# A change to a kernel

A Trainium2 kernel in Tile. Each change is traced through the code before it is run; then its result is given, and at the end why.

## The inputs

From the reference program:

~~~python
D_MODEL = 1024
BATCH = 1
SEQ = 1024
DEPTH = 1
HG_HEADS = 4
HG_DK = 128
HG_DV = 128
HG_CHUNK = 64
HG_QK_WIDTH = HG_HEADS * HG_DK
HG_V_WIDTH = HG_HEADS * HG_DV
ATT_Q_HEADS = 8
ATT_KV_HEADS = 2
ATT_GROUP = ATT_Q_HEADS // ATT_KV_HEADS
ATT_HEAD_DIM = 64
ATT_Q_WIDTH = ATT_Q_HEADS * ATT_HEAD_DIM
ATT_KV_WIDTH = ATT_KV_HEADS * ATT_HEAD_DIM
WINDOW = 128
ATT_BLOCK = 128
PROJ_SIZES = (HG_QK_WIDTH, HG_QK_WIDTH, HG_V_WIDTH, HG_V_WIDTH,
              ATT_Q_WIDTH, ATT_KV_WIDTH, ATT_KV_WIDTH, D_MODEL, D_MODEL)
PROJ_WIDTH = sum(PROJ_SIZES)
N_GROUPS = 4
EXPERTS_PER_GROUP = 8
N_EXPERTS = N_GROUPS * EXPERTS_PER_GROUP
TOP_K_IN_GROUP = 2
D_EXPERT = 512
MOE_BLOCK = 256
DN_ALPHA = (2.0 * DEPTH) ** 0.25
DN_BETA = (8.0 * DEPTH) ** -0.25
LN_EPS = 1e-5
RMS_EPS = 1e-6
NEG_INF = -1e30
kernel_name = "hybrid_hgrn2_swa_hiermoe_deepnorm"
_drawn_inputs = setup_inputs
def setup_inputs(seed: int = 0) -> dict:
    key = jax.random.key(seed)
    ks = jax.random.split(key, 20)
    n = jax.random.normal
    f32 = jnp.float32
    L = DEPTH
    return {
        "x": n(ks[0], (BATCH, SEQ, D_MODEL), f32),
        "lb_logits": 0.1 * n(ks[1], (DEPTH + 1, HG_QK_WIDTH), f32),
        "w_in": n(ks[2], (L, D_MODEL, PROJ_WIDTH), f32) * D_MODEL ** -0.5,
        "hg_norm_w": 1.0 + 0.02 * n(ks[3], (L, HG_DV), f32),
        "sinks": 0.5 * n(ks[4], (L, ATT_Q_HEADS), f32),
        "w_branch_a": n(ks[5], (L, HG_V_WIDTH, D_MODEL), f32) * HG_V_WIDTH ** -0.5,
        "w_branch_b": n(ks[6], (L, ATT_Q_WIDTH, D_MODEL), f32) * ATT_Q_WIDTH ** -0.5,
        "w_out": n(ks[7], (L, D_MODEL, D_MODEL), f32) * (D_MODEL ** -0.5 * DN_BETA),
        "ln1_g": 1.0 + 0.02 * n(ks[8], (L, D_MODEL), f32),
        "ln1_b": 0.02 * n(ks[9], (L, D_MODEL), f32),
        "router_group_w": n(ks[10], (L, D_MODEL, N_GROUPS), f32) * D_MODEL ** -0.5,
        "router_group_b": 0.01 * n(ks[11], (L, N_GROUPS), f32),
        "router_expert_w": n(ks[12], (L, D_MODEL, N_EXPERTS), f32) * D_MODEL ** -0.5,
        "router_expert_b": 0.01 * n(ks[13], (L, N_EXPERTS), f32),
        "w_exp_gate": n(ks[14], (L, N_EXPERTS, D_MODEL, D_EXPERT), f32) * D_MODEL ** -0.5,
        "w_exp_up": n(ks[15], (L, N_EXPERTS, D_MODEL, D_EXPERT), f32) * D_MODEL ** -0.5,
        "w_exp_down": n(ks[16], (L, N_EXPERTS, D_EXPERT, D_MODEL), f32) * (D_EXPERT ** -0.5 * DN_BETA),
        "ln2_g": 1.0 + 0.02 * n(ks[17], (L, D_MODEL), f32),
        "ln2_b": 0.02 * n(ks[18], (L, D_MODEL), f32),
    }
def setup_inputs(seed=0):
    import zlib
    import numpy as np
    out = dict(_drawn_inputs(seed))
    spreads = {}
    factors = {'lb_logits': 7.395,
     'hg_norm_w': 22.478,
     'sinks': 19.7,
     'router_group_b': 25.445,
     'router_expert_b': 5.706,
     'ln2_g': 8.265,
     'ln2_b': 8.349}
    for name, (base, spread) in spreads.items():
        noise = np.random.default_rng([zlib.crc32(name.encode()), seed]).standard_normal(out[name].shape)
        drawn = base * np.exp(spread * noise) if base else spread * noise
        out[name] = __import__('jax').numpy.asarray(drawn.astype(out[name].dtype))
    for name, factor in factors.items():
        out[name] = (out[name] * factor).astype(out[name].dtype)
    return out
~~~

## The kernel

This version passes the check below. Parts that the changes do not touch are left out, as marked.

~~~python
import numpy as np
import concourse.bass as bass
import concourse.tile as tile
from concourse import mybir
F32 = mybir.dt.float32
F32R = mybir.dt.float32r
I32 = mybir.dt.int32
AF = mybir.ActivationFunctionType
ALU = mybir.AluOpType
AX = mybir.AxisListType
PSUM = bass.MemoryType.PSUM
DRAM = bass.MemoryType.DRAM
T = 1024
D = 1024
NE = 32
# ... lines 16 to 20 left out
LAST = (7, 15, 23, 31)
ORDER = tuple(e for e in range(NE) if e not in LAST) + LAST
RUNS = [slice(b, b + 32) for b in range(0, 128, 32)]
LEVELS = (64, 32, 16, 8, 4, 2, 1)
def constants():
# ... lines 26 to 33 left out
    parts["slot"] = np.tile(np.arange(128)[None, :], (128, 1))
# ... lines 35 to 42 left out
    where, at, arrays = {}, 0, []
    for k, a in parts.items():
# ... lines 45 to 47 left out
        arrays.append(a)
# ... lines 49 to 51 left out
class Builder:
    S2 = {"ob", "as", "aph", "apl", "ach", "acl", "oT", "hq", "hk", "hl", "hv", "hg", "hkd", "hkT", "hqb", "hst", "hE", "hS", "hsq", "ho",
          "rxT", "rlT", "hh", "hth", "htl"}
    NQ = 18
    NX = 9
    NRAW = 14
    LA = 3
# ... lines 59 to 61 left out
    def tile(self, shape, dt, tag, bufs, name=None):
# ... lines 63 to 69 left out
    def q8(self, shape, dt=F32, name="q8"):
        return self.tile(shape, dt, "q8", self.NQ, name)
    def q4(self, shape, pair, dt=F32):
        if pair in self.pairs:
            t = self.pairs.pop(pair)[:, 1024:2048]
# ... lines 75 to 119 left out
    def setup(self):
        nc, a = self.nc, self.a
        nc.scalar.preload_act_table_set("natural_log_exp_and_others")
        self.const = self.tile([128, NCORE], F32, "base", 1, "const")
        self.mhalf = self.tile([128, 8], F32, "base", 1, "mhalf")
# ... lines 125 to 127 left out
        self.zd = dr.tile([T, D], F32, name="zd")
# ... lines 129 to 151 left out
    def split_x(self, half, raws):
        self.xh.append([])
        self.xl.append([])
        for raw in raws:
            h, l = self.halved(raw)
            self.xh[half].append(h)
            self.xl[half].append(l)
# ... lines 159 to 198 left out
    def weave(main, filler, total, start=0.0):
        fed, t = 0.0, 0.0
        for i, fn in enumerate(main):
# ... lines 202 to 204 left out
            fn()
        while t is not None:
            t = next(filler, None)
    def att_proj(self):
# ... lines 209 to 212 left out
        x0.append(self.load_x(0, 1))
        raw.append(self.wload_half(2048, 1))
# ... lines 215 to 226 left out
        def first():
            w, xs = [], self.split_x(0, x0)
            gens = [self.proj_T(w, ct, 0) for ct in range(2)]
            for j in range(4):
                next(xs)
                if j % 2 == 0:
                    w.append(self.wsplit_half(raw[j // 2]))
# ... lines 234 to 239 left out
        w = first()
# ... lines 241 to 252 left out
        for half in range(2):
# ... lines 254 to 259 left out
            vts.append(vt)
# ... lines 261 to 266 left out
    def attention(self):
        nc = self.nc
        lo, hi = slice(0, 64), slice(64, 128)
        V = {}
# ... lines 271 to 321 left out
        def turn(n, g):
            s = V.pop(("s", n, g))
# ... lines 324 to 336 left out
        def values(n, g):
            o_ps = self.bank("pa", (128, 4, 128))
            todo = [(b, p) for b, parts in V.pop(("p", n, g)) for p in parts]
            for j in range(2):
                for k, (b, p) in enumerate(todo):
                    nc.tensor.matmul(o_ps[:, 2 * j:2 * j + 2], self.av[:, b, j], p[:, 2 * j:2 * j + 2],
                                     start=k == 0, stop=k == len(todo) - 1)
# ... lines 344 to 349 left out
            if g:
                self.store_T(V.pop(("o", n)), self.obd, n)
# ... lines 352 to 358 left out
        return [fn for _, fn in sorted(groups, key=lambda t: t[0])]
# ... lines 360 to 383 left out
        self.nw = self.tile([128, 128], F32, "base", 1, "nw")
        nc.sync.dma_start(self.nw, a["norm_w"].partition_broadcast(128))
    def stream(self):
# ... lines 387 to 389 left out
        raws = [self.wload(cols.pop(0)), self.wload(cols.pop(0))]
        w = self.wsplit(raws.pop(0))
        for p in plan:
# ... lines 393 to 397 left out
            w = self.wsplit(raws.pop(0)) if raws else None
            if cols:
                raws.append(self.wload(cols.pop(0)))
# ... lines 401 to 455 left out
    def hgrn(self):
        nc = self.nc
        mm = nc.tensor.matmul
        V = {}
# ... lines 460 to 469 left out
        def load(n):
            t0 = slice(n * 128, n * 128 + 128)
            for nm, src in (("hl", self.hl[:, :, t0]), ("hk", self.hk[:, :, t0]), ("hq", self.hq[:, :, t0]),
                            ("hv", self.hv[t0].rearrange("p (h k) -> p h k", h=4)),
                            ("hg", self.hg[t0].rearrange("p (h k) -> p h k", h=4))):
                V[nm, n] = self.tile([128, 4, 128], F32, nm, 2)
                nc.sync.dma_start(V[nm, n], src)
# ... lines 477 to 503 left out
        def level(n, h, pp, shift):
            e, st = V.pop(("e", n, h)), V["st", n]
# ... lines 506 to 513 left out
            def post():
# ... lines 515 to 521 left out
            return post
# ... lines 523 to 527 left out
        def levels(n, hs):
# ... lines 529 to 531 left out
            for post in posts:
                post()
# ... lines 534 to 553 left out
        def state(n):
            kd, v, ebl = V.pop(("kd", n)), V["hv", n], V["d", n][2]
# ... lines 556 to 566 left out
        def output(n):
            st, v, qb, gt = V.pop(("st", n)), V["hv", n], V["d", n][1], V["hg", n]
# ... lines 569 to 582 left out
        def out(n):
            self.out_T(V.pop(("o", n)).rearrange("p h d -> p (h d)"), self.oad, n, "pb")
        none = lambda: None
        groups = []
        for n in range(8):
            at = 4 * n
            groups += [(at, lambda n=n: (prep_diag(n), prep_levels(n, (1, 2))), lambda n=n: levels(n, (1, 2))),
                       (at + 1, lambda n=n: prep_levels(n, (4, 8)), lambda n=n: levels(n, (4, 8))),
                       (at + 2, lambda n=n: (n < 7 and load(n + 1), prep_levels(n, (16, 32))), lambda n=n: levels(n, (16, 32))),
# ... lines 592 to 595 left out
        load(0)
# ... lines 597 to 608 left out
    def mixing_loads(self):
# ... lines 610 to 623 left out
        def load_gates(half, jt):
            self.gates[jt] = []
            for b in range(2):
                g = self.st2()
                nc.sync.dma_start(g, self.gated[8 * b + jt, :, half * 512:half * 512 + 512])
                self.gates[jt].append(g)
        return load_wab, load_o, load_gates
    def at(self, b, fn, first=False):
        d = self.stages.setdefault(b, [])
        d.insert(0 if first else len(d), fn)
    def halves(self, dst, key, raw, eng=None):
        dst[key] = self.halved(raw, eng)
    def mixing_start(self):
        load_wab, load_o, load_gates = self.loads = self.mixing_loads()
        def first():
            for j in range(4):
                load_o(-2, 0, "ba"[j // 2], j % 2)
        def second():
            for fn in self.stages.pop(-2):
                fn()
# ... lines 644 to 646 left out
        def third():
            for fn in self.stages.pop(-2):
                fn()
            load_wab(2, 1)
        return first, second, third
    def mixing(self):
# ... lines 653 to 668 left out
        wo, xr, mg, u, before = {}, {}, {}, {}, {}
        wab, ot, gates, stages, halves = self.wab, self.ot, self.gates, self.stages, self.halves
        load_wab, load_o, load_gates = self.loads
        def at(d, b, fn):
            d.setdefault(b, []).append(fn)
# ... lines 674 to 681 left out
        def branch(half, jt):
            pss = []
            h, l = wab.pop(jt)
            for b, nm in enumerate("ab"):
# ... lines 686 to 689 left out
                pss.append(ps)
# ... lines 691 to 694 left out
            def post():
                ga, gb = gates.pop(jt)
# ... lines 697 to 701 left out
            return post
        def project(b, i, c):
# ... lines 704 to 713 left out
            def post():
# ... lines 715 to 721 left out
            return post
        def norm(b, i, t, mv):
            for c in range(2):
                self.scale(t, mv, g1, b1, c)
            self.at(b + 2 * (i < 7), lambda: store(i, t))
# ... lines 727 to 729 left out
            for n, d in enumerate(batch[1]):
                fn = self.batch[n]
                if n < 2:
                    self.at(b + d, lambda fn=fn: fn(i, t))
                elif i == batch[0][-1]:
                    self.late_stages.setdefault(b + d, []).append(fn)
        def store(i, t):
            for d in (self.x1d, self.zd):
                nc.sync.dma_start(d[i * 128:i * 128 + 128, :], t)
        main = []
        for half in range(2):
            b0 = 16 * half
            for jt in range(8):
                main.append(lambda b, half=half, jt=jt: branch(half, jt))
# ... lines 744 to 747 left out
            for i in range(4 * half, 4 * half + 4):
                bi = b0 + 8 + 2 * (i % 4)
                for c in range(2):
                    main.append(lambda b, i=i, c=c: project(b, i, c))
# ... lines 752 to 757 left out
        for b in range(24, 31):
            if b != 27:
                at(before, b, lambda b: self.fetch())
        at(before, 6, lambda b: constants())
        tick, gen = 0, None
        while tick < 2 * len(main) or stages or self.late_stages:
            post = None
            if tick < 2 * len(main):
                if tick % 2 == 0:
                    for fn in before.pop(tick // 2, []):
                        fn(tick // 2)
                    gen = main[tick // 2](tick // 2)
                    next(gen)
                else:
                    post = self.run(gen)
            due = stages.get(tick, [])
            while due:
                due.pop(0)()
            stages.pop(tick, None)
            if post:
                post()
            for fn in self.late_stages.pop(tick, []):
                fn()
            self.warm(self.WARM.get(tick, 0))
            tick += 1
            if tick >= 2 * len(main) - 1:
                for _ in range(2 if tick < 2 * len(main) + 1 else 1):
                    self.fetch(True)
# ... lines 786 to 799 left out
    def small(self, n, nm, bufs=1):
        return self.tile([128] + (list(n) if isinstance(n, tuple) else [n]), F32, "r" + nm, bufs)
    BATCHES = ((0, 1), (4, 5, 6, 10, 14)), ((2, 3), (4, 5, 6, 10, 14)), ((4, 5), (2, 3, 4, 6, 7)), ((6, 7), (1, 2, 2, 3, 4))
    def router(self, batch):
        nc, vec, t = self.nc, self.nc.vector, self.small
        V = {}
# ... lines 806 to 808 left out
        def turn(i, x1):
            V["xT", i] = []
            for j in range(2):
# ... lines 812 to 816 left out
                V["xT", i].append(xT)
        def logits(i, _):
            lg = self.pa[0:36, 0:128]
            for j, xT in enumerate(V.pop(("xT", i))):
# ... lines 821 to 831 left out
        def choose():
# ... lines 833 to 847 left out
            for j in range(2):
                ms.append(first_max(em, 32, "ab"[j], eid[:, :, j:j + 1]))
# ... lines 850 to 857 left out
            sums = [self.asum]
            for k in range(n):
                new = t(32, "sum", 6)
                if sums[-1] is None:
                    vec.tensor_copy(new, asg[:, k])
                else:
                    vec.tensor_add(new, sums[-1], asg[:, k])
                sums.append(new)
            self.asum = sums[-1]
            vec.tensor_reduce(gs, ge, axis=AX.X, op=ALU.add)
            V["r"] = asg, oh, sums, gs, d
        def place():
            asg, oh, sums, gs, d = V["r"]
            b0 = batch[0]
            rk = self.pa[:, 288:288 + 32 * n].rearrange("p (n c) -> p n c", n=n)
            for k in range(n):
                nc.tensor.matmul(rk[:, k], self.c("lt"), asg[:, k], start=True, stop=sums[k] is None)
                if sums[k] is not None:
                    nc.tensor.matmul(rk[:, k], self.c("ones"), sums[k], start=False, stop=True)
            wt = self.wt[:, b0:b0 + n]
            pay = self.x4([128, n, 2, 2, 32], F32, "rpay")
            for k in range(n):
                vec.tensor_scalar(pay[:, k, :, 0], oh[:, k], self.c("tok")[:, b0 + k:b0 + k + 1], None, op0=ALU.mult)
            den = t((n, 1), "den")
            vec.tensor_scalar(den, d, ALPHA, ALPHA, op0=ALU.mult, op1=ALU.add)
            vec.tensor_mul(den, den, gs)
            vec.reciprocal(wt[:, :, 0:1], den)
            vec.tensor_mul(wt[:, :, 1:2], wt[:, :, 0:1], d)
            rr = t((n, 2, 32), "rr", 1)
            for j in range(2):
                vec.tensor_mul(rr[:, :, j], oh[:, :, j], rk)
            vec.tensor_reduce(self.rank[:, b0:b0 + n], rr, axis=AX.X, op=ALU.add)
            at = self.x4([128, n, 2, 128], F32, "rat")
            for k in range(n):
                for j in range(2):
                    vec.tensor_scalar(pay[:, k, j, 1], oh[:, k, j], wt[:, k, j:j + 1], None, op0=ALU.mult)
            for k in range(n):
                for j in range(2):
                    vec.tensor_scalar(at[:, k, j], self.c("slot"), self.rank[:, b0 + k, j:j + 1], None, op0=ALU.is_equal)
            V["t"] = at, pay
        def enter():
            at, pay = V["t"]
            for k in range(n):
                for j in range(2):
                    nc.tensor.matmul(self.table, at[:, k, j], pay[:, k, j].rearrange("p c e -> p (c e)"),
                                     start=batch[k] + j == 0, stop=batch[k] == 7 and j == 1)
        return turn, logits, choose, place, enter
    def slots(self):
        nc = self.nc
        self.xg = [self.x4(name=f"xg{i}") for i in range(2)]
        for t in self.xg:
            nc.gpsimd.memset(t, 0.0)
        self.gi = self.tile([128, 32], I32, "base", 1, "gi")
        self.tw = self.tile([128, 32], F32, "base", 1, "tw")
        nc.vector.tensor_scalar(self.gi, self.table[:, 0:32], FAR, None, op0=ALU.add)
        nc.vector.tensor_copy(self.tw, self.table[:, 32:64])
        for e in range(2):
            self.gather(e)
        self.V = {}
        for i in range(self.LA):
            self.halve(i)
        cn = self.pa[:, 416:448]
        nc.tensor.matmul(cn, self.c("ones"), self.asum, start=True, stop=True)
        mx = self.tile([128, 1], F32, "cmx", 1)
        nc.vector.tensor_reduce(mx, cn, axis=AX.X, op=ALU.max)
        self.most = self.tile([128, 1], I32, "base", 1, "cmi")
        nc.vector.tensor_copy(self.most, mx)
        self.warm(20)
    def column(self, t, e):
        x = ORDER[e]
        return t[:, x:x + 1]
    def gather(self, e):
        if e < NE:
            self.gather_rows(self.xg[e % 2], self.x1d, e)
    def gather_rows(self, to, rows, e):
        self.nc.gpsimd.indirect_dma_start(to, None, rows, bass.IndirectOffsetOnAxis(ap=self.column(self.gi, e), axis=0),
                                          bounds_check=T - 1, oob_is_err=False)
    def accumulate(self, idx, y):
        self.nc.gpsimd.indirect_dma_start(self.zd, bass.IndirectOffsetOnAxis(ap=idx, axis=0), y, None,
                                          bounds_check=T - 1, oob_is_err=False, compute_op=ALU.add)
    def first_pieces(self):
        self.pieces = []
        def gu(e):
            self.pieces.extend((e, m, kp) for m in ("w_g", "w_u") for kp in range(4))
        def d(e):
            self.pieces.extend((e, "w_d", k) for k in range(4))
        gu(0)
        for e in range(NE - 1):
            gu(e + 1)
            d(e)
# ... lines 948 to 954 stand in the diff
            return
        e, m, k = self.pieces[2 * n]
        r = self.q8([128, 2, D] if m == "w_d" else [128, 4, 512], name="er")
        ins = self.nc.sync.dma_start(r, self.a[m][ORDER[e], k // 2])
        if n >= self.DEEP:
            self.after(ins, self.fetched[n - self.DEEP])
        self.fetched.append(ins)
        self.raws[n] = r
    DEEP = 4
    def after(self, ins, other, why="order"):
        D_ = mybir.DependencyInfo(mybir.DependencyClass.Sync, mybir.DependencyReason.DATA)
        self.tc.add_manual_dep(getattr(ins, "ins", ins), getattr(other, "ins", other).name, D_, reason=why)
    def turn_x(self, e):
        nc = self.nc
        if e >= NE:
            return
        x = self.xg[e % 2]
        pss = []
        for j in range(2):
            ps = self.bank("pb", (128, 4, 128))
            for k in range(4):
                nc.tensor.transpose(ps[:, k], x[:, (4 * j + k) * 128:(4 * j + k + 1) * 128], self.c("ident"))
            pss.append(ps)
        def post():
            whole = self.whole(e, "w_g")
            xh = self.x4([128, 8, 128], F32 if whole else F32R, "xh")
            xl = None if whole else self.x4([128, 8, 128], F32R, "xl")
            for j, ps in enumerate(pss):
                if whole:
                    nc.scalar.copy(xh[:, 4 * j:4 * j + 4], ps)
                else:
                    self.split(xh[:, 4 * j:4 * j + 4], xl[:, 4 * j:4 * j + 4], ps)
            self.V["x", e] = xh, xl
            self.gather(e + 2)
        return post
    def turn_h(self, e):
        nc = self.nc
        hh = self.V.pop(("h", e))
        ps = self.bank("pb", (128, 4, 128))
        for k in range(4):
            nc.tensor.transpose(ps[:, k], hh[:, k * 128:k * 128 + 128], self.c("ident"))
        def post():
            if self.whole(e, "w_d"):
                th, tl = self.tile([128, 4, 128], F32, "hth", 2), None
                nc.scalar.copy(th, ps)
            else:
                th = self.tile([128, 4, 128], F32R, "hth", 2)
                tl = self.tile([128, 4, 128], F32R, "htl", 2)
                self.split(th, tl, ps)
            self.V["hT", e] = th, tl
        return post
    def product(self, out, xh, xl, h, l, start, stop):
        if l is None:
            self.nc.tensor.matmul(out, xh, h, start=start, stop=stop)
        else:
            self.mm3(out, xh, xl, h, l, start, stop)
    def piece(self, e, m, k):
        nc = self.nc
        part = lambda t, *i: None if t is None else t[(slice(None),) + i]
        if m == "w_d":
            th, tl = self.V["hT", e]
            if k == 0:
                self.V["d", e] = self.bank("mm"), self.bank("mm")
            if e == NE - 1:
                if k < 3:
                    return None
                todo = [(c, j) for c in range(2) for j in range(4)]
            else:
                todo = [(c, k) for c in range(2)]
            for c, j in todo:
                h, l = self.V["w", e, m, j]
                cs = slice(512 * c, 512 * c + 512)
                self.product(self.V["d", e][c], th[:, j], part(tl, j), h[:, 0, cs], part(l, 0, cs), j == 0, j == 3)
            return (lambda: self.result(e)) if k == 3 else None
        h, l = self.V.pop(("w", e, m, k))
        if k == 0:
            self.V[m, e] = self.bank("mm")
        ps = self.V[m, e]
        xh, xl = self.V["x", e]
        for i in range(2):
            self.product(ps, xh[:, 2 * k + i], part(xl, 2 * k + i), h[:, i], part(l, i), k + i == 0, k == 3 and i == 1)
        if k < 3:
            return None
        def post():
            if m == "w_g":
                hh = self.tile([128, 512], F32, "hh", 2)
                nc.scalar.activation(hh, ps, AF.Silu)
                self.V["h", e] = hh
            else:
                hh = self.V["h", e]
                nc.vector.tensor_mul(hh, hh, ps)
        return post
    def result(self, e):
        nc = self.nc
        pss = self.V.pop(("d", e))
        tw = self.column(self.tw, e)
        if e >= NE - len(LAST):
            self.finish(e, pss, tw)
            return
        y = self.x4(name="y")
        for j, ps in enumerate(pss):
            nc.scalar.activation(y[:, j * 512:j * 512 + 512], ps, AF.Copy, scale=tw)
        self.accumulate(self.column(self.gi, e), y)
    def halve(self, i):
        if i >= len(self.pieces):
            return
        raw = self.raws[i // 2]
# ... lines 1062 to 1069 stand in the diff
        self.warm(6)
        post()
        self.steps = {}
        def turn(i, fn):
            post = fn()
            self.step(i + 1, post)
        at = {p: i for i, p in enumerate(self.pieces)}
        turns = {3: [lambda: self.turn_x(1)]}
        for e in range(NE):
            g = at[e, "w_u", 3] + 4
            turns.setdefault(g, []).append(lambda e=e: self.turn_h(e))
# ... lines 1081 to 1100 stand in the diff
                fn()
    def final(self, first):
        nc = self.nc
        self.zs, self.zf, self.stores = [], {}, []
        def constants():
            self.g2 = self.bcast("ln2_g", "x4")
# ... lines 1107 to 1116 stand in the diff
            nc.scalar.activation(self.x4(name="w"), self.zs[i], AF.Copy, accum_out=s)
            return s
        def store(i):
# ... lines 1120 to 1130 stand in the diff
        if s.shape[1] == 2:
            vec.tensor_scalar(m, s[:, 0:1], s[:, 1:2], -1.0 / D, op0=ALU.add, op1=ALU.mult)
        else:
            vec.tensor_scalar(m, s, -1.0 / D, None, op0=ALU.mult)
        def square():
            nc.scalar.activation(self.x4(name="w"), z, AF.Square, bias=m, accum_out=v)
        def gain():
            self.rsqrt(v, 1.0 / D, LN_EPS / ALPHA ** 2)
            vec.scalar_tensor_tensor(z, z, m, self.g2, op0=ALU.add, op1=ALU.mult)
        def shift():
            vec.scalar_tensor_tensor(z, z, v, self.b2, op0=ALU.mult, op1=ALU.add)
            then()
        for n, fn in ((1, square), (2, gain), (4, shift)):
            self.step(self.now + n, fn)
    def finish(self, e, pss, tw):
        nc = self.nc
        z, s = self.zf[e], self.tile([128, 2], F32, "fs2", 3)
        for j, ps in enumerate(pss):
            c = slice(j * 512, j * 512 + 512)
            nc.vector.scalar_tensor_tensor(z[:, c], ps, tw, z[:, c], op0=ALU.mult, op1=ALU.add, accum_out=s[:, j:j + 1])
        def write():
            ins = nc.gpsimd.indirect_dma_start(self.a["out"], bass.IndirectOffsetOnAxis(ap=self.column(self.gi, e), axis=0), z, None,
                                               bounds_check=T - 1, oob_is_err=False)
            for other in self.stores:
                self.after(ins, other)
        self.norm2(z, s, lambda: self.step(max(self.stored, self.now), write) if self.now < self.stored else write())
    def overflow(self):
        tc, nc = self.tc, self.nc
        rv = nc.values_load(self.most[0:1, 0:1], min_val=0, max_val=T, skip_runtime_bounds_check_because="counts of T tokens")
        with tc.If(rv > 128):
            with tc.For_i(128, rv, 128):
                self.next_places()
                with tc.For_i(0, NE, 1) as e:
                    self.more(e)
    def next_places(self):
        nc, vec = self.nc, self.nc.vector
        vec.tensor_scalar(self.rank, self.rank, -128.0, None, op0=ALU.add)
        tab = self.bank("tb", (128, 64))
        for i in range(8):
            for j in range(2):
                oh = self.small(32, "ooh")
                vec.tensor_scalar(oh, self.c("low"), self.eid[:, i, j:j + 1], None, op0=ALU.is_equal)
                pay = self.small((2, 32), "opay")
                vec.tensor_scalar(pay[:, 0], oh, self.c("tok")[:, i:i + 1], None, op0=ALU.mult)
                vec.tensor_scalar(pay[:, 1], oh, self.wt[:, i, j:j + 1], None, op0=ALU.mult)
                at = self.small(128, "oat", 1)
                vec.tensor_scalar(at, self.c("slot"), self.rank[:, i, j:j + 1], None, op0=ALU.is_equal)
                nc.tensor.matmul(tab, at, pay.rearrange("p c e -> p (c e)"), start=i + j == 0, stop=i == 7 and j == 1)
        out = self.small(64, "otab", 1)
        vec.tensor_scalar(out[:, 0:32], tab[:, 0:32], FAR, None, op0=ALU.add)
        vec.tensor_copy(out[:, 32:64], tab[:, 32:64])
        nc.sync.dma_start(self.tab, out)
    def more(self, e):
        nc = self.nc
        tb = self.tile([128, 2, 1], F32, "otb", 1)
        nc.sync.dma_start(tb, self.tab.rearrange("p (c e) -> p c e", c=2)[:, :, bass.ds(e, 1)])
        ix = self.tile([128, 1], I32, "oix", 1)
        nc.vector.tensor_copy(ix, tb[:, 0])
        x = self.x4()
        nc.vector.memset(x, 0.0)
        nc.gpsimd.indirect_dma_start(x, None, self.x1d, bass.IndirectOffsetOnAxis(ap=ix, axis=0),
                                     bounds_check=T - 1, oob_is_err=False)
        xT = self.x4([128, 8, 128])
        for j in range(2):
            ps = self.bank("pb", (128, 4, 128))
            for k in range(4):
                nc.tensor.transpose(ps[:, k], x[:, (4 * j + k) * 128:(4 * j + k + 1) * 128], self.c("ident"))
            nc.scalar.copy(xT[:, 4 * j:4 * j + 4], ps)
        out = []
        for nm in ("w_g", "w_u"):
            ps = self.bank("mm")
            for k in range(8):
                w = self.st2()
                nc.sync.dma_start(w, self.a[nm][bass.ds(e, 1), k // 4].rearrange("o p i c -> (o p) i c")[:, k % 4])
                nc.tensor.matmul(ps, xT[:, k], w, start=k == 0, stop=k == 7)
            out.append(ps)
        hh = self.tile([128, 512], F32, "hh", 2)
        nc.scalar.activation(hh, out[0], AF.Silu)
        nc.vector.tensor_mul(hh, hh, out[1])
        ps = self.bank("pb", (128, 4, 128))
# ... lines 1211 to 1215 left out
        for j in range(2):
            ps = self.bank("mm")
            for k in range(4):
                w = self.st2()
                wv = self.a["w_d"][bass.ds(e, 1), k // 2].rearrange("o p i c -> (o p) i c")
# ... lines 1221 to 1224 left out
    def build(self):
        pool = self.tc.tile_pool
        with pool(name="base", bufs=1) as self.base, pool(name="dr", bufs=1, space=DRAM) as self.dr:
# ... lines 1228 to 1238 left out
            with pool(name="sb2", bufs=1, reuse_waits="tile") as self.sb, \
                    pool(name="ps2", bufs=1, space=PSUM, reuse_waits="tile") as self.ps, self.pe_order():
                groups = self.hgrn()
                for n, fn in zip((8, 6, 4), self.mixing_start()):
                    groups.insert(len(groups) - n, fn)
# ... lines 1244 to 1255 left out
def blocks(w):
    n = 2048 // w.shape[2]
    return np.ascontiguousarray(w.reshape(NE, 2, n, 128, w.shape[2]).transpose(0, 1, 3, 2, 4))
def arrays(inputs):
    f = {k: np.ascontiguousarray(v) for k, v in inputs.items()}
    return {
# ... lines 1262 to 1276 left out
        "w_d": blocks(f["w_exp_down"][0]),
# ... lines 1278 to 1292 left out
~~~

## The check

Each version is built for the chip and then run in the instruction-level simulator with its race detector on. The run must end, and the outputs must be finite and agree with the reference within bounds. A version can fail by a data race, a semaphore race, a deadlock, NaN or inf, wrong values, a read of memory that it has not written, or a refusal by the build. The simulator fills memory that was never written with NaN and refuses most reads of bytes that still belong to an earlier tile. Tile gives a tile its slot at its first write; tiles of one tag take their slots in the order in which the code first writes them, while other ready work may be reordered; a deadlock over slots is found when the kernel is built. The race detector takes semaphore waits and drains, with what follows from them, as order. Queue order serves between TensorE's matmuls and transposes, except in the row-tile case below; on another engine it does not order a compute instruction's write after an earlier compute instruction's read, whatever the distance. It also counts as data races, when nothing orders them, two engines on one PSUM bank and 32-partition quadrant, reads included; two matmuls from different row tiles of one tiling mode into one bank and quadrant; and two Pool instructions in which different Q7 cores both read or both write the same 16 partitions, the cores being counted from each operand's start partition. A wait on an engine's compute instruction covers its earlier compute instructions. Most reads of SBUF or PSUM bytes last written under another tensor's name are refused, padding included.

## Change 1, to the kernel above

~~~diff
--- before.py
+++ after.py
@@ -948,7 +948,7 @@
         d(NE - 1)
         self.raws, self.fetched = {}, []
     def whole(self, e, m):
-        return e == NE - 1 or e == NE - 2 and m != "w_d"
+        return e == NE - 1
     def fetch(self, first=False):
         n = len(self.fetched)
         if 2 * n >= len(self.pieces) or first and n >= self.NRAW:
@@ -1062,8 +1062,9 @@
         n = raw.shape[1] // 2
         raw = raw[:, n * (i % 2):n * (i % 2) + n]
         self.V[("w",) + self.pieces[i]] = (raw, None) if self.whole(*self.pieces[i][:2]) else self.halved(raw)
-    def step(self, at, fn):
-        self.steps.setdefault(int(at), []).append(fn)
+    def step(self, at, fn, urgent=False):
+        fns = self.steps.setdefault(int(at), [])
+        fns.insert(0 if urgent else len(fns), fn)
     def moe(self):
         n = len(self.pieces)
         post = self.turn_x(0)
@@ -1081,20 +1082,24 @@
             if e + 2 < NE:
                 turns.setdefault(at[e, "w_d", 1], []).append(lambda e=e: self.turn_x(e + 2))
         first = at[NE - len(LAST) - 1, "w_d", 3]
+        self.late = []
         self.final(first)
         for i in range(n):
-            self.halve(i + self.LA)
             self.now = i
-            for fn in self.steps.pop(i, []):
+            todo = [lambda: self.halve(i + self.LA)]
+            todo[i <= first and 1:0] = self.steps.pop(i, [])
+            for fn in todo:
                 fn()
             for fn in turns.pop(i, []):
                 turn(i, fn)
             post = self.piece(*self.pieces[i])
             if post:
-                self.step(i + 1 + (i < n - 4), post)
-            if i % 2 and (i > first + 1 or 2 * len(self.fetched) < first + 20):
+                self.step(i + 1 + (i < n - 4), post, i > first)
+            if i % 2:
                 for _ in range(1 if i < first + 4 else 2):
-                    self.fetch()
+                    if i > first + 6 or 2 * len(self.fetched) < first + 24:
+                        if len(self.fetched) + len(self.late) < (i + self.LA) // 2 + self.NQ - 1:
+                            self.fetch()
         while self.steps:
             self.now = min(self.steps)
             for fn in self.steps.pop(self.now):
@@ -1107,10 +1112,12 @@
             self.b2 = self.bcast("ln2_b", "x4")
         def load(i):
             z = self.q4([128, D], ("z", i // 2))
-            nc.sync.dma_start(z, self.zd[i * 128:i * 128 + 128, :])
+            self.late += [i] * (1 - i % 2)
+            nc.gpsimd.dma_start(z, self.zd[i * 128:i * 128 + 128, :])
             self.zs.append(z)
         def rows(e):
             self.zf[e] = self.q4([128, D], ("zf", e // 2))
+            self.late += [e] * (1 - e % 2)
             self.gather_rows(self.zf[e], self.zd, e)
         def sums(i):
             s = self.tile([128, 1], F32, "fs", 3)
@@ -1120,11 +1127,11 @@
             self.stores.append(nc.sync.dma_start(self.a["out"][i * 128:i * 128 + 128, :], self.zs[i]))
         self.step(first - 1, constants)
         for i in range(8):
-            self.step(first + 3 + 2 * (i // 2), lambda i=i: load(i))
-            self.step(first + 18 + 2.4 * i, lambda i=i: self.step(self.now + 1, lambda s=sums(i): self.norm2(self.zs[i], s, lambda: store(i))))
+            self.step(first + 3 + i // 2, lambda i=i: load(i))
+            self.step(first + 17 + 2.4 * i, lambda i=i: self.step(self.now + 1, lambda s=sums(i): self.norm2(self.zs[i], s, lambda: store(i))))
         for j in range(len(LAST)):
-            self.step(first + 4 + j, lambda j=j: rows(NE - len(LAST) + j))
-        self.stored = int(first + 18 + 2.4 * 7) + 6
+            self.step(first + 7 + j, lambda j=j: rows(NE - len(LAST) + j))
+        self.stored = int(first + 17 + 2.4 * 7) + 6
     def norm2(self, z, s, then):
         nc, vec = self.nc, self.nc.vector
         m, v = self.tile([128, 1], F32, "fm", 4), self.tile([128, 1], F32, "fv", 4)
~~~

### Trace

1. Hunks in order.
 - `whole`: expert position 30 (`NE - 2`) is no longer whole for `w_g`/`w_u`. This touches `halve`, `turn_x` and `product`, with tag x4 for `xl` and F32R operands.
 - `step`: gains `urgent`, which inserts at the front of a step's list.
 - `moe` body: `self.late`, the order of steps against `halve`, urgent posts after `first`, and a new fetch rule on tag q8 (18 slots).
 - `load`: the z rows come by `nc.gpsimd.dma_start`. `late` counts one entry per q8 pair, and `rows` does the same.
 - Timings: loads at `first + 3 + i // 2`, sums from `first + 17`, rows from `first + 7`, and `stored` recomputed.

2. Indices. `gu(0)` is 0..7. Each e then adds eight `gu(e+1)` pieces from 8+12e and four `w_d` pieces at 16+12e..19+12e. n = 8+31·12+4 = 384, which is 192 raws. `first` = 19+12·27 = 343. `gu(29)` is 344..351, d(28) 352..355, gu(30) 356..363, d(29) 364..367, gu(31) 368..375, d(30) 376..379, d(31) 380..383.

3. Are the operands of position 30 consistent? `turn_x(30)` runs its post at 354 with `whole` False, so `xh` and `xl` are F32R and written by `self.split`. Pieces 356..363 get `self.halved(raw)`, so `l` is not None and `product` takes `mm3`. `whole(30, "w_d")` was already False, so `turn_h` is unchanged. Both sides switch together, and position 29 uses the same path.

4. Does x4 still fit? The body of `x4` is left out. By program order at 345 the tag holds xg0, xg1, xh29, xl29, g2, b2 and y(27): seven. In the new tail it holds xg1, g2, b2, xh30, xl30 and one "w": six. The need does not exceed what the code before the change already had.

5. The slice `todo[i <= first and 1:0]`. For i ≤ 343 it is `[1:0]`, an insertion at 1, so halve runs first. Afterwards it is `[False:0]`, an insertion at 0, so steps run first. The lambda is called in the same trip, so `i` is right. `self.now = i` precedes everything, and new steps land at now+1 or later, or at `stored` when now < stored. No step is lost.

6. Does every halve find its raw? The count starts at 14 and one fetch per odd i gives 184 at i=339. The cap `2*len < 367` then holds it. At 351 late=5, limit 189, count 186. At 353 late=6, limit 189, count 188. At 355 limit 190, count 190. At 357 count 191, and at 359 count 192. halve(362) at 359 needs raw 181, which is present.

7. Can q8 slots deadlock? `halved` is left out. The hardest case is assumed, in which each split piece's h and l also occupy one q8 slot. After each odd trip the guard bounds unhalved raws plus late tiles at 17, leaving one slot.
 - i=349: raws 176..183 (8), halves 4, late 4: 16.
 - i=351: raws 177..185 (9), halves 4, late 5: 18.
 - i=352: `rows(30)` is next. Piece 351 releases its half, so 9+3+6=18. halve(355) then waits for piece 352, whose halves exist; raw 177 is released afterwards.
 - i=353: 8 raws, 4 halves, 6 late: 18. The two fetches take the slots of pieces 353 and 354, and halve(357) takes that of piece 355.
 - i=355: the fetches wait for pieces 356 and 357. Then raws 179..189 (11), half 358 and late 6 make 18. halve(359) waits for piece 358, which has its halves, and raw 179 goes free.
 - i=357 and 359 repeat this with pieces 359/360 and 361/362. After 359 there is no further fetch, and the count falls.
 Each waiting allocation depends on a piece whose weights are already split.

8. Does such a piece depend on ACT or DVE work issued behind the waiting halve? Piece 355 follows `turn_h(29)`, which reads hh(29), finished by the `w_u` post at step 353, before halve(357) at 354. The transpose post at 354 now precedes that halve. Piece 358 follows w_g30's bank, first written at 356; w_g29 and w_u29 were read at steps 349 and 353. Piece 360 takes another mm bank; finish(28) at step 357 precedes halve(361) at 358. The mm buffer count is left out, but bank order and the steps of these posts are unchanged. The circle is not closed.

9. Whole raws of position 31 stay until their piece runs, so the guard undercounts them. Their first halve is at i=365, after the last fetch at 359, and the remaining raws with six late tiles leave room. That undercount costs nothing.

10. The z loads on Pool's queue. The accumulate for position 27 comes at step 345 (343+2), before load(0) at 346 and rows(28) at 350. The Trainium skill's DMA page says one queue does not order a read after a write and that the completion semaphore is needed. Here `zd` is a pool tile, so the RAW dependency is tracked and gets that semaphore. Source and destination are both F32, and a plain copy from GpSimd is legal. The two loads of a pair write disjoint halves of one tile.

11. Are all stores listed before a write uses `self.stores`? The last sum is at int(376.8)=376, norm2 at 377, shift and store at 381. `stored` is 376+6=382. finish(28) at 357 and finish(29) at 369 defer their writes to 382. finish(30) at 381 ends at 385 and finish(31) at 384 ends at 388. Every write follows eight stores and carries the manual dependency on each.

12. zf order: rows(28..31) run at 350..353, and finish(28) reads at 357. `LAST` has one expert per group and both picks lie in one group, so no token meets two late experts.

13. Small tags: fv and fm have 4 slots. norm2 runs at 357, 361, 363, 365, 368, 369, 370, 373, 375, 377, 381, 384, each live four steps. At 365 those of 361, 363 and 365 are live, and at 370 those of 368, 369 and 370: three. fs holds one or two of 3.

14. Weighing: the riskiest new accesses are the late q8 first writes at 346..359 together with the `zd` reads moved to Pool. The first is closed by `(i + self.LA) // 2 + self.NQ - 1`, which keeps a slot for halves, and the second by the tracked dependency on `zd`. The residue is slot deadlock through unseen helper code. The forecast is a pass.

Verdict before the run: it passes the check (chance of passing: 86 in 100).

### Result

The version passed the check. It also gave the right result on a Trainium2 chip.

## Why change 1 passed

A near version deadlocked:

~~~text
DeadlockException: Deadlock detected!
Tile zf_12896 (needed by I-12899, InstDMACopy from kernel.py::933) is waiting for a slot of tag 'q8' of pool 'base' (bufs=18); all of that tag's slots are held by er_12554, er_12574, er_12607, er_12641, er_12672, er_12692, er_12715, er_12735, er_12768, er_12835, er_12861, er_12863, er_12892, er_12894, z_12837, z_12849, z_12865, z_12880.
If the tiles on a line above must be live at the same time, raise bufs= for their tag or give some of them another tag.
  line 1292, in kernel: with tile.TileContext(nc) as tc:
~~~

From that version to this one:

~~~diff
--- before.py
+++ after.py
@@ -949,5 +949,5 @@
         self.raws, self.fetched = {}, []
     def whole(self, e, m):
-        return e == NE - 1 or e == NE - 2 and m != "w_d"
+        return e == NE - 1
     def fetch(self, first=False):
         n = len(self.fetched)
@@ -1083,4 +1083,5 @@
                 turns.setdefault(at[e, "w_d", 1], []).append(lambda e=e: self.turn_x(e + 2))
         first = at[NE - len(LAST) - 1, "w_d", 3]
+        self.late = []
         self.final(first)
         for i in range(n):
@@ -1095,7 +1096,9 @@
             if post:
                 self.step(i + 1 + (i < n - 4), post, i > first)
-            if i % 2 and (i > first + 1 or 2 * len(self.fetched) < first + 26):
+            if i % 2:
                 for _ in range(1 if i < first + 4 else 2):
-                    self.fetch()
+                    if i > first + 6 or 2 * len(self.fetched) < first + 24:
+                        if len(self.fetched) + len(self.late) < (i + self.LA) // 2 + self.NQ - 1:
+                            self.fetch()
         while self.steps:
             self.now = min(self.steps)
@@ -1110,8 +1113,10 @@
         def load(i):
             z = self.q4([128, D], ("z", i // 2))
+            self.late += [i] * (1 - i % 2)
             nc.gpsimd.dma_start(z, self.zd[i * 128:i * 128 + 128, :])
             self.zs.append(z)
         def rows(e):
             self.zf[e] = self.q4([128, D], ("zf", e // 2))
+            self.late += [e] * (1 - e % 2)
             self.gather_rows(self.zf[e], self.zd, e)
         def sums(i):
~~~

The tight place is tag `q8`: 18 slots for fetched raws, split halves, z pairs and zf pairs.

In the near version its fetch rule allowed 185 raws by trip 341, then one at 345 and two each at 347 and 349: 190. At trip 350 pieces up to 352 are halved, so raws 176..189 are held. Those are the 14 `er` tiles, and the 4 `z` pairs fill the rest. Rows(28) at 350 asks for `zf_12896`, exactly the message. Raw 176 would be released by halve(353), traced after `rows`; why nothing breaks that wait is likely in left-out code.

The new gate `if i > first + 6 or 2 * len(self.fetched) < first + 24` stops at 184 raws until trip 351. At 350 that leaves raws 176..183 plus 4 z pairs, 12 slots besides the halves, so zf fits. Later, `len(self.fetched) + len(self.late) < (i + self.LA) // 2 + self.NQ - 1`, fed by the two `late` lines, caps held raws plus late tiles at 17: 14 after 351, 16 after 353, then 17.

The slot count comes from the code and the message; no skill page decides it.

The trace in hindsight. The forecast was right, and steps 6 and 7 decided it: step 6's counts 184, 186, 188, 190, 191, 192 recount correctly. Step 7 rested on the left-out `halved`, with a guess kept as worst case: "each split piece's h and l also occupy one q8 slot". The message does not contradict it: 14 er and 4 z fill the tag once pieces 350 to 352 have run and released their halves. So its totals stand: "late 4: 16", "late 5: 18", "9+3+6=18" and "late 6 make 18". At 353, "6 late: 18" is 14 raws and late tiles and 4 halves before the two fetches. The conclusion survives, since each waiting allocation depends on a piece whose weights are already split. Step 8 depended on the unseen mm buffer count. The pass settles the doubts about slots at build time; the chip run gave right values.

To carry over. When prefetches and late tiles share one slot tag, count the holders at each late tile's first write, including raws whose release is traced after it, and check that the fetch rule counts the late tiles too.
